# A change to a kernel

A Trainium2 kernel in raw Bass. Each change is traced through the code before it is run; then its result is given, and at the end why.

## The inputs

From the reference program:

~~~python
D_MODEL = 1024
BATCH = 1
SEQ = 512
DEPTH = 1
HEAD_DIM = 64
D_MIX = D_MODEL
D_CONV = D_MIX // 2
D_ATTN = D_MIX - D_CONV
N_HEADS = D_ATTN // HEAD_DIM
CONV_WIDTH = 3
DILATED_BRANCHES = ((128, 1), (512, 4), (2048, 16))
BLOCK = 128
D_FF = ((-(-8 * D_MODEL // 3) + 255) // 256) * 256
D_IN = 3 * D_CONV + 3 * D_ATTN
EPS = 1e-6
SSM_WIDTH = D_MODEL // 2
SSM_GROUP = 16
SSM_GROUPS = SSM_WIDTH // SSM_GROUP
SSM_STATE = 64
SSM_CHUNK_MAX = 512
DT_MIN = 1e-3
DT_MAX = 1e-1
ATTN_HEADS = 8
ATTN_WIDTH = ATTN_HEADS * HEAD_DIM
IDX_HEADS = 8
IDX_DIM = 64
IDX_SCALE = (IDX_HEADS * IDX_DIM) ** -0.5
TOPK_MAX = 256
Q_BLOCK = 128
RMS_EPS = 1e-6
IN_WIDTHS = (
    SSM_WIDTH,
    SSM_WIDTH,
    ATTN_WIDTH,
    HEAD_DIM,
    HEAD_DIM,
    ATTN_WIDTH,
    IDX_HEADS * IDX_DIM,
    IDX_DIM,
    IDX_HEADS,
    D_MODEL,
    D_MODEL,
)
IN_COLS = sum(IN_WIDTHS)
IN_SPLITS = tuple(int(s) for s in np.cumsum(IN_WIDTHS)[:-1])
_drawn_inputs = setup_inputs
def setup_inputs(seed=0):
    out = dict(first_inputs(seed))
    for name, value in second_inputs(seed + 1).items():
        if name != "x":
            out[name + "_2"] = value
    return out
def setup_inputs(seed=0):
    import zlib
    import numpy as np
    out = dict(_drawn_inputs(seed))
    spreads = {}
    factors = {'norm_g_2': 8.0,
     'b_mod_2': 8.0,
     'a_re_2': 64.0,
     'a_im_2': 64.0,
     'b_re_2': 64.0,
     'b_im_2': 64.0,
     'c_re_2': 64.0,
     'c_im_2': 64.0,
     'log_dt_2': 64.0,
     'b_glu_2': 57.596}
    for name, (base, spread) in spreads.items():
        noise = np.random.default_rng([zlib.crc32(name.encode()), seed]).standard_normal(out[name].shape)
        drawn = base * np.exp(spread * noise) if base else spread * noise
        out[name] = __import__('jax').numpy.asarray(drawn.astype(out[name].dtype))
    for name, factor in factors.items():
        out[name] = (out[name] * factor).astype(out[name].dtype)
    return out
~~~

## The kernel

This version passes the check below. Parts that the changes do not touch are left out, as marked.

~~~python
import concourse.bass as bass
from concourse import mybir
from contextlib import ExitStack
import numpy as np
F32 = mybir.dt.float32
F32R = mybir.dt.float32r
I32 = mybir.dt.int32
ALU = mybir.AluOpType
ACT = mybir.ActivationFunctionType
AX = mybir.AxisListType
P = 128
S = 512
TB = S // P
D = 1024
KD = D // P
HALF = D // 2
KH = HALF // P
HD = 64
NPAIR = 4
# ... lines 20 to 26 left out
IDX_SCALE = float((8 * 64) ** -0.5)
G2, NST, GP = 32, 64, 16
NCH = G2 * NST // P
# ... lines 30 to 40 left out
N_IX = N_KV + 2
N_S5 = N_IX + 2 * NPAIR
# ... lines 43 to 47 left out
OFF = [0, 512, 896, 1152, 1280]
V_GMIX, V_CONV, V_GCONV, V_GATT, V_GFFN, V_C, V_NG, V_BMOD, V_BGLU, V_DSK, V_FG, V_GQ, V_GK = \
    0, 8, 20, 24, 28, 36, 44, 52, 76, 84, 88, 96, 97
NV1 = 98
W_ARE, W_AIM, W_LDT = 0, 16, 32
NV2 = 48
C_ID, C_DG, C_BD, C_M1, C_END = 0, 128, 256, 384, 896
# ... lines 55 to 65 left out
class Steps:
    def __init__(self, eng, sem):
        self.eng, self.sem, self.base, self.k, self.i, self.per = eng, sem, 0, 0, None, 0
    def mark(self, ins):
        ins.then_inc(self.sem, 1)
        self.k += 1
        return self.k
    def need(self, k=None):
        k = self.k if k is None else k
        self.eng.wait_ge(self.sem, self.base + k if self.i is None else self.i * self.per + (self.base + k))
# ... lines 76 to 80 left out
def program(nc, io):
    (x, g_mix, w_in, conv_w, g_q, g_k, g_conv_out, g_attn_out, w_out, g_ffn, w_gate, w_up, w_down,
     c_2, norm_g_2, w_mod_2, b_mod_2, w_in_2, a_re_2, a_im_2, b_re_2, b_im_2, c_re_2, c_im_2,
     d_skip_2, log_dt_2, w_glu_2, b_glu_2, w_a_o_2, w_b_o_2, w_out_2, final_g_2, consts) = io[:-1]
    out = io[-1]
    e_dram = nc.dram_tensor("rotations", [NCH, P, 2, S], F32, kind="Internal").ap()
    with ExitStack() as ctx:
        base = (nc.sbuf_base + 63) // 64 * 64
        top = [base]
        def at(name, shape, dt=F32, off=None):
            size = 4 * int(np.prod(shape[1:]))
            if off is None:
                off = top[0]
                top[0] += (size + 31) // 32 * 32
            return nc.alloc_sbuf_tensor_at(name, shape, dt, offset=off)
        def sem(name):
            return ctx.enter_context(nc.semaphore(name))
        PB = [ctx.enter_context(nc.psum_tensor(f"bank{b}", [P, S], F32)) for b in range(8)]
        SB, TBANK, OB = (PB[4], PB[5]), (PB[6], PB[2]), PB[7]
        xT = at("xT", [P, KD, S])
        hH, hL = at("hH", [P, KD, S], F32R), at("hL", [P, KD, S], F32R)
# ... lines 102 to 104 left out
        cst = at("cst", [P, C_M1])
        vec, svec = at("vec", [P, NV1]), at("svec", [P, NV2])
        ones = at("ones", [P, P])
        epst = at("epst", [P, 1])
        csil, mod, gs = at("csil", [P, KD]), at("mod", [P, 3 * KD]), at("gs", [P, KD])
        mx, nmx, rs, rinv = (at(n, [P, 8]) for n in ("mx", "nmx", "rs", "rinv"))
        sm = at("sm", [P, 24])
        sp = at("sp", [P, 20, NCH])
        spi = at("spi", [P, NCH], I32)
        hbg, ldt = at("hbg", [P, KH]), at("ldt", [P, 2])
        m8 = at("m8", [P, 3, 8])
# ... lines 116 to 122 stand in the diff
            at(n, [P, S], F32, A0 + 2048 * j) for j, n in enumerate(names))
        cuP = at("cuP", [P, S + 2], F32, A0 + 2048 * 13)
        mixH, mixL = at("mixH", [P, KD, S], F32R, A0 + 32768), at("mixL", [P, KD, S], F32R, A0 + 49152)
        macc = at("macc", [P, 3 * D], F32, A0 + 65536)
        mraw = [at(f"mraw{s}", [P, D], F32, A0 + 77824 + 4096 * s) for s in range(2)]
        ssc, ssa = at("ssc", [P, S], F32, A0 + 86016), at("ssa", [P, S], F32, A0 + 88064)
        rc, ra = at("rc", [P, S], F32, A0), at("ra", [P, S], F32, A0 + 2048)
        nt1, nt2 = at("nt1", [P, S], F32, A0 + 4096), at("nt2", [P, S], F32, A0 + 6144)
        wo1, wo2 = at("wo1", [P, S], F32, A0 + 8192), at("wo2", [P, S], F32, A0 + 10240)
# ... lines 132 to 152 left out
        r1, gt, ut, sg, a32, sqx = (at(n, [P, S], F32, B0 + 26624 + 2048 * j) for j, n in
# ... lines 154 to 164 left out
        kvraw, kiraw = at("kvraw", [P, S], F32, B0), at("kiraw", [P, S], F32, B0 + 2048)
        xaS = at("xaS", [P, S], F32, B0 + 20480)
        mask1 = at("mask1", [P, S], F32, B0 + 40960)
        pw = at("pw", [P, 2, LEVELS, NCH], F32, B0 + 43008)
# ... lines 169 to 176 stand in the diff
        gfree = [sem(f"gfree{s}") for s in range(2)]
# ... lines 178 to 186 stand in the diff
        tr_mm, t_free, pv, o_free, yo_rdy = (sem(n) for n in ("tr_mm", "t_free", "pv", "o_free", "yo_rdy"))
        ssum, ssm, rr, nt_done = (sem(n) for n in ("ssum", "ssm", "rr", "nt_done"))
        x1_rdy, x1h, x1l = sem("x1_rdy"), sem("x1h"), sem("x1l")
        sg_rdy, a32_rdy, ah_rdy, a_done, dn_done = (sem(n) for n in ("sg_rdy", "a32_rdy", "ah_rdy", "a_done", "dn_done"))
        mod_mm, pw_rdy, e_out = sem("mod_mm"), sem("pw_rdy"), sem("e_out")
        sq2_rdy, sq2_used, h2f, h2h, h2_done = (sem(n) for n in ("sq2_rdy", "sq2_used", "h2f", "h2h", "h2_done"))
        trig_a, trig_r = sem("trig_a"), sem("trig_r")
        kdup, bd_rdy, s5_tr, s5_ev, bb_rdy, rot_rdy = (
            sem(n) for n in ("kdup", "bd_rdy", "s5_tr", "s5_ev", "bb_rdy", "rot_rdy"))
        kv_tr, kv_ev, ix_ready, relu_rdy, r_used = (sem(n) for n in ("kv_tr", "kv_ev", "ix_ready", "relu_rdy", "r_used"))
        xa_rdy, bu_done, bu_free, h_rdy, y_mm, y_free, yg_rdy, ya_h, ya_done = (
            sem(n) for n in ("xa_rdy", "bu_done", "bu_free", "h_rdy", "y_mm", "y_free", "yg_rdy", "ya_h", "ya_done"))
        e_full = [sem(f"e_full{s}") for s in range(2)]
        e_used = sem("e_used")
        th_rdy, y2h, y2_done, ybh, yb_done = (
            sem(n) for n in ("th_rdy", "y2h", "y2_done", "ybh", "yb_done"))
        mg_rdy, mgh, mg_done = sem("mg_rdy"), sem("mgh"), sem("mg_done")
        x3_rdy, xf_rdy, xf_tr, ot_done, fin = (sem(n) for n in ("x3_rdy", "xf_rdy", "xf_tr", "ot_done", "fin"))
        def wait(eng, s, v):
            if not (isinstance(v, int) and v <= 0):
                eng.wait_ge(s, v)
        class Slot:
            def __init__(self, first, j=0, per=0, i=0):
                c = first + j
                self.par = c % 2
                self.n = c + per * i if isinstance(i, int) else i * per + c
                self.half = c // 2 + per // 2 * i if isinstance(i, int) else i * (per // 2) + c // 2
                self.gf = self.half - (KF // 2 if c >= N_KV else 0)
            def next(self, k=2):
                s = Slot(0)
                s.par, s.n, s.half, s.gf = self.par, self.n + k, self.half + k // 2, self.gf + k // 2
                return s
# ... lines 219 to 221 left out
            eng.wait_ge(gfree[s.par], s.gf + 1)
        def blk(t, k):
            return t[:, k * P:(k + 1) * P]
# ... lines 225 to 232 stand in the diff
                wait(sp_, lo_done, s.n - 1)
                dst = raw[s.par][:].rearrange("p (k c) -> p k c", k=shape)[:, :, 0:width]
                sp_.dma_start(dst, src).then_inc(w_full[s.par], 16)
# ... lines 236 to 273 left out
            def at_(i, last):
                s = Slot(N_AT + 1, 0, 2, i)
                wait(sp_, lo_done, s.n - 1)
                for e in range(2):
                    dst = raw[s.par][:].rearrange("p (k e c) -> p k e c", k=KH, e=2)[:, :, e, :]
                    src = w_glu_2[0].rearrange("(k p) c -> p k c", p=P)[:, :, bass.ds(i * P + e * HALF, P)]
                    sp_.dma_start(dst, src).then_inc(glu_full if e else w_full[s.par], 16)
# ... lines 281 to 285 left out
            with sp_.Fori(0, KD // 2) as i:
                load(Slot(N_AB, 0, 2, i), cols(w_a_o_2, i * (2 * P), 2 * P), 2 * P, KH)
                load(Slot(N_AB, 1, 2, i), cols(w_b_o_2, i * (2 * P), 2 * P), 2 * P, KH)
            with sp_.Fori(0, KD // 2) as i:
                for s in range(2):
                    load(Slot(N_O2, s, 2, i), cols(w_out_2, i * (2 * P) + s * P))
            for t in range(TB):
                sp_.wait_ge(fin, t + 1)
                sp_.dma_start(out[0, t * P:(t + 1) * P, :], out_tok[:, t, :]).then_inc(out_done, 16)
            sp_.wait_ge(out_done, 16 * TB)
# ... lines 296 to 317 stand in the diff
                    pool.dma_start(mraw[m % 2][:], w_mod_2[0][bass.ds(i * (2 * P) + (m // 3) * P, P),
                                                             (m % 3) * D:(m % 3 + 1) * D]).then_inc(m_full[m % 2], 16)
            pool.wait_ge(pw_rdy, 1)
            pool.wait_ge(pv, 2 * NPAIR)
            st = Steps(pool, pstep)
            with pool.Fori(0, NCH // 2) as i:
# ... lines 324 to 347 left out
            for e, (b, c) in enumerate(((b_re_2, c_re_2), (b_im_2, c_im_2))):
                pool.dma_start(braw[:, e], b[0].rearrange("(s g) n p -> (g n) s p", g=2)).then_inc(s5_in, 16)
                pool.dma_start(craw[:, e], c[0].rearrange("(k g) p n -> (g p) k n", g=8)).then_inc(s5_in, 16)
            pool.wait_ge(s5_ev, 2)
            pool.wait_ge(s5_cv, 1)
# ... lines 353 to 359 left out
            def rotations(c, i):
                pool.wait_ge(e_used, i * 4 + (c + 1))
                src = e_dram[bass.ds(i * 4 + c, 1)] if not isinstance(i, int) else e_dram[i * 4 + c:i * 4 + c + 1]
                pool.dma_start(ebuf[c % 2][:], src.rearrange("a p e t -> (a p) e t")).then_inc(e_full[c % 2], 16)
# ... lines 364 to 388 left out
        def _(pe):
            mm = nc.tensor.matmul
            def transposes(dst, srcs, idn=ident):
                for t, src in enumerate(srcs):
                    m, kk = src.shape[1], src.shape[0]
                    ins = nc.tensor.transpose(dst[0:m, t * P:t * P + kk], src, idn[0:kk, 0:kk])
                return ins
            def products(s, terms):
                pe.wait_ge(lo_done, s.n + 1)
                for k, rh, rl, o, a, z in terms:
                    mm(o, blk(wH[s.par], k), rh, start=a, stop=False)
                    mm(o, blk(wH[s.par], k), rl, start=False, stop=False)
                    ins = mm(o, blk(wL[s.par], k), rh, start=False, stop=z)
                ins.then_inc(slot_used, 1)
            def project(s, m=P, each=None):
                wait(pe, gfree[s.par], s.gf)
                pe.wait_ge(lo_done, s.n + 1)
                o = PB[s.par][0:m, :]
                for k in range(KD):
                    a, b = wH[s.par][:, k * P:k * P + m], wL[s.par][:, k * P:k * P + m]
                    if each is not None:
                        pe.wait_ge(each, k + 1)
                    mm(o, a, hH[:, k, :], start=(k == 0), stop=False)
                    mm(o, a, hL[:, k, :], start=False, stop=False)
                    ins = mm(o, b, hH[:, k, :], start=False, stop=(k == KD - 1))
                ins.then_inc(slot_used, 1)
# ... lines 415 to 424 left out
            def attend(a, v, vcol):
# ... lines 426 to 431 left out
                wait(pe, o_free, a + 1)
                for hh in range(2):
                    r = slice(HD * hh, HD * hh + HD)
                    pe.wait_ge(t_free, a * 8 + (4 * hh + 4 + 2))
                    for kb in range(TB):
                        ins = mm(OB[r, P * kb:S], v[:, kb, vcol(hh)], pT[:, hh, OFF[kb]:OFF[kb + 1]],
                                 start=(kb == 0), stop=(kb == TB - 1), skip_group_check=True)
                    ins.then_inc(pv, 1)
# ... lines 440 to 459 stand in the diff
                for e, sq in enumerate((sqq, sqk)):
                    mm(SB[e][:], bdones, sq[:], start=True, stop=True).then_inc(ss_mm, 1)
            def mix(i, last):
                for j in range(3):
                    project(Slot(3, j, 6, i))
                freed(pe, Slot(2, 0, 6, i))
                transposes(PB[3], [vT[:, blkc(b)] for b in range(TB)]).then_inc(vtr, 1)
# ... lines 467 to 469 left out
                if not last:
                    qkv(6, i)
                pe.wait_ge(vt_done, i + 1)
# ... lines 473 to 479 stand in the diff
                mix(i, False)
            mix(NPAIR - 1, True)
            pe.wait_ge(ssum, 1)
            mm(PB[4][:], ones[:], ssc[:], start=True, stop=True).then_inc(ssm, 1)
            pe.wait_ge(ssum, 2)
            mm(PB[5][:], ones[:], ssa[:], start=True, stop=True).then_inc(ssm, 1)
            for c in range(3 * KD):
                ins = mm(PB[6][:, c:c + 1], macc[:, blkc(c)], ones[:, 0:1], start=True, stop=True)
            ins.then_inc(mod_mm, 1)
# ... lines 489 to 496 left out
            mm(PB[4][:], ones[:], ss1[:], start=True, stop=True).then_inc(ssm, 1)
# ... lines 498 to 501 left out
            def down(i, first, last):
                for s in range(2):
# ... lines 504 to 510 left out
                    for d in (range(KD) if not first or s else (2, 3, 4, 5, 6, 7, 0, 1)):
# ... lines 512 to 516 left out
                        ins = mm(PB[d][:], blk(wL[s], d), rh, start=False, stop=z, skip_group_check=True)
                        if z and d < KD - 1:
                            ins.then_inc(dn_done, 1)
                    ins.then_inc(slot_used, 1)
# ... lines 521 to 524 left out
            for d in range(KD):
                pe.wait_ge(sq2_rdy, d + 1)
                mm(PB[0][:], ones[:], (sqx, a32)[d % 2][:], start=(d == 0), stop=(d == KD - 1),
                   skip_group_check=True).then_inc(sq2_used, 1)
# ... lines 529 to 557 left out
            def y_out(j, c):
# ... lines 559 to 562 left out
                for e, h in enumerate(((hr0, hr1)[c % 2], (hi0, hi1)[c % 2])):
                    ins = mm(OB[:], cpS[:, c, e, :], h[:], start=False, stop=(c == 3 and e == 1), skip_group_check=True)
                ins.then_inc(y_mm, 1)
            def s5(j, last):
                pe.wait_ge(bb_rdy, j + 1)
                pe.wait_ge(xa_rdy, j + 1)
                for c in range(4):
                    pe.wait_ge(bu_free, j * 4 + (c + 1))
                    r = slice(32 * c, 32 * c + 32)
                    for e in range(2):
                        ins = mm((SB if c % 2 == 0 else TBANK)[e][:], bbS[r, e, :], xaS[r, :], start=True, stop=True)
# ... lines 574 to 604 left out
            pe.wait_ge(y2_done, KH)
            pe.wait_ge(yb_done, KH)
# ... lines 607 to 612 left out
            def to_tokens(i):
                for s in range(2):
                    pe.wait_ge(xf_rdy, i * 2 + (s + 1))
                    wait(pe, ot_done, i * 2 + 1)
                    transposes(TBANK[s], [(t3, t4)[s][:, blkc(b)] for b in range(TB)]).then_inc(xf_tr, 1)
# ... lines 618 to 625 left out
            for t in range(TB):
                ins = mm(PB[4][:, t:t + 1], gr[:, blkc(t)], ones[:, 0:1], start=True, stop=True)
            ins.then_inc(ssm, 1)
        @block.scalar
        def _(act):
            A = nc.scalar.activation
            def copy(o, i_, scale=1.0):
                return A(o, i_, ACT.Copy, scale=scale)
            def split_hi(s):
                act.wait_ge(w_full[s.par], s.half * 16 + 16)
                wait(act, slot_used, s.n - 1)
                copy(wH[s.par][:], raw[s.par][:]).then_inc(hi_done, 1)
            def used(s):
                act.wait_ge(slot_used, s.n + 1)
            def rsqrt(o, ps, scale, k, done):
                act.wait_ge(ssm, k)
                A(o, ps, ACT.Ln, bias=epst[:, 0:1], scale=scale).then_inc(astep, 1)
                a_n[0] += 1
                act.wait_ge(astep, a_n[0])
                A(o, o, ACT.Exp, scale=-0.5).then_inc(done, 1)
            a_n = [0]
# ... lines 647 to 669 stand in the diff
            def qkv(first, i, a):
                s = [Slot(first, j, 6, i) for j in range(3)]
                wait(act, qn_rdy, a)
                wait(act, ss_mm, a * 2)
                for sl, dst, sq in ((s[0], qraw, sqq), (s[1], kraw, sqk)):
                    used(sl)
                    copy(dst[:], PB[sl.par][:])
                    A(sq[:], PB[sl.par][:], ACT.Square).then_inc(gfree[sl.par], 1)
                    split_hi(sl.next())
                used(s[2])
                wait(act, vtr, a)
                copy(vT[:], PB[s[2].par][:]).then_inc(gfree[s[2].par], 1)
            def head_rsqrt(a):
                for e, r in enumerate((rq, rk)):
                    act.wait_ge(ss_mm, a * 2 + (e + 1))
                    A(r[:], SB[e][:], ACT.Ln, bias=epst[:, 0:1], scale=1.0 / HD).then_inc(ss_rd, 1)
                    act.wait_ge(ss_rd, a * 2 + (e + 1))
                    A(r[:], r[:], ACT.Exp, scale=-0.5).then_inc(rs_rdy, 1)
            def softmax(a):
                for hh in range(2):
                    act.wait_ge(nm, a * 2 + (hh + 1))
                    for b in range(TB):
                        c = 4 * hh + b
                        l = L[:, hh, CB[b]:CB[b + 1]]
                        ins = A(l, l, ACT.Exp, bias=nmx[:, c:c + 1], accum_out=rs[:, c:c + 1])
                    ins.then_inc(ex, 1)
            def p_evac(a):
                for hh in range(2):
                    for kb in range(TB):
                        act.wait_ge(tr_mm, a * 8 + (4 * hh + kb + 1))
                        n = S - P * kb
                        copy(pT[:, hh, OFF[kb]:OFF[kb + 1]], TBANK[kb % 2][:, 0:n]).then_inc(t_free, 1)
            def mix(i, last):
# ... lines 703 to 705 left out
                if not (isinstance(i, int) and i == 0):
                    wait(act, ych, i + 1)
                copy(u_s[:], PB[u.par][:]).then_inc(gfree[u.par], 1)
# ... lines 709 to 715 left out
                A(dyn(mixH, i), yc[:], ACT.Identity, scale=vec[:, bass.ds(i + V_GCONV, 1)]).then_inc(ych, 1)
# ... lines 717 to 791 left out
            with act.Fori(0, NPAIR) as i:
# ... lines 793 to 798 left out
                for hh in range(2):
                    for b in range(1, TB):
# ... lines 801 to 803 left out
                        A(relu_b[u % 2][:, 0:P * (b + 1)], SB[u % 2][:, 0:P * (b + 1)], ACT.Relu,
                          scale=IDX_SCALE).then_inc(relu_rdy, 1)
# ... lines 806 to 866 left out
            with act.Fori(0, KD // 2) as i:
# ... lines 868 to 871 left out
                for e in range(2):
                    act.wait_ge(mg_rdy, i * 2 + (e + 1))
                    copy(dyn(hH, i * 2 + e), dyn(tga, i * 2 + e), 0.5).then_inc(mgh, 1)
            def out2(i, last):
                for s in range(2):
# ... lines 877 to 883 left out
                    A((t3, t4)[s][:], dyn(xT, d), ACT.Identity, scale=vec[:, bass.ds(d + V_FG, 1)]).then_inc(xf_rdy, 1)
# ... lines 885 to 888 left out
            A(sm[:, 12:16], PB[4][:, 0:4], ACT.Ln, bias=epst[:, 0:1], scale=1.0 / D).then_inc(astep, 1)
            a_n[0] += 1
            act.wait_ge(astep, a_n[0])
            A(sm[:, 16:20], sm[:, 12:16], ACT.Exp, scale=-0.5).then_inc(rr, 1)
        @block.vector
        def _(dve):
            v = nc.vector
            TT, TS, STT = v.tensor_tensor, v.tensor_scalar, v.scalar_tensor_tensor
            MU, AD, SU = ALU.mult, ALU.add, ALU.subtract
# ... lines 898 to 903 left out
            def split_lo(s):
                dve.wait_ge(hi_done, s.n + 1)
                TT(wL[s.par][:], raw[s.par][:], wH[s.par][:].bitcast(F32), SU).then_inc(lo_done, 1)
            def used(s):
                dve.wait_ge(slot_used, s.n + 1)
            def newton(r, ss, scale, ta, tb):
                mark(TS(ta, ss, scale, EPS, MU, AD))
                mark(TT(tb, r, r, MU))
                need()
                mark(TT(tb, tb, ta, MU))
                need()
                mark(TS(tb, tb, -0.5, 1.5, MU, AD))
                need()
                return mark(TT(r, r, tb, MU))
            for s, n in ((sc_free, 2), (m_used, 3), (r_used, 3), (bu_free, 2), (e_used, 2), (h_rdy, 1), (ot_done, 1), (ya_done, 1)):
                for _ in range(n):
# ... lines 920 to 955 stand in the diff
                for f in fs:
                    need()
                    mark(f())
            MAGIC, PI, TWO_PI = 12582912.0, 3.1415925, 6.283185307179586
            LN2H, LN2L = 0.693359375, -2.12194440e-4
            def exp(dst, src):
                z, n, r, p = par(8), par(9), par(10), par(11)
                seq(lambda: TS(z, src, -87.0, 88.0, ALU.max, ALU.min),
                    lambda: TS(n, z, 1.4426950408889634, MAGIC, MU, AD),
                    lambda: TS(n, n, MAGIC, None, SU),
                    lambda: STT(r, n, -LN2H, z, MU, AD),
                    lambda: STT(r, n, -LN2L, r, MU, AD),
                    lambda: TS(p, r, 1 / 5040, None, MU))
                for c in (1 / 720, 1 / 120, 1 / 24, 1 / 6, 1 / 2, 1.0):
                    seq(lambda: STT(p, p, c, r, AD, MU))
                seq(lambda: TS(n, n, 127.0, None, AD),
                    lambda: v.tensor_copy(spi[:], n),
                    lambda: TS(spi[:], spi[:], 23, None, ALU.logical_shift_left),
# ... lines 974 to 979 stand in the diff
            C3 = TWO_PI - C1 - C2
            th, n, r, t = par(2), par(9), par(4), par(10)
            seq(lambda: TT(th, aim, par(0), MU),
                lambda: TS(n, th, 1 / TWO_PI, MAGIC, MU, AD),
                lambda: TS(n, n, MAGIC, None, SU),
                lambda: STT(th, n, -C1, th, MU, AD),
                lambda: STT(th, n, -C2, th, MU, AD),
                lambda: STT(th, n, -C3, th, MU, AD),
                lambda: TS(r, th, PI, -PI, ALU.min, ALU.max),
                lambda: TS(par(5), th, TWO_PI / 4, None, AD),
                lambda: TS(t, par(5), PI, -TWO_PI, ALU.is_gt, MU),
                lambda: TT(par(5), par(5), t, AD),
# ... lines 992 to 997 stand in the diff
            seq(lambda: TT(nr, par(1), cs, MU),
                lambda: TS(nr, nr, -1.0, None, AD),
                lambda: TT(ni, par(1), sn, MU),
# ... lines 1001 to 1006 left out
                lambda: TT(crr, crr, t, AD),
                lambda: TT(crr, crr, rd, MU),
                lambda: TT(cri, ni, are, MU),
# ... lines 1010 to 1015 stand in the diff
                c, s = pw[:, 0, k, :], pw[:, 1, k, :]
                need()
                mark(TT(par(9), c, s, SU))
                mark(TT(par(10), c, s, AD))
                need()
                mark(STT(pw[:, 1, k + 1, :], c, 2.0, s, MU, MU))
# ... lines 1022 to 1024 left out
            def qk_norm(a):
# ... lines 1026 to 1028 left out
                STT(kn[:], kraw[:], vec[:, V_GK:V_GK + 1], rk[:], MU, MU).then_inc(qn_rdy, 1)
            def score_max(a, masks):
                for hh in range(2):
# ... lines 1032 to 1038 left out
                    TS(nmx[:, 4 * hh:4 * hh + 4], mx[:, 4 * hh:4 * hh + 4], -1.0, None, MU).then_inc(nm, 1)
            def normalise(a):
                for hh in range(2):
# ... lines 1042 to 1044 left out
                    for b in range(TB):
                        l = L[:, hh, CB[b]:CB[b + 1]]
                        ins = TS(l, l, rinv[:, 4 * hh + b:4 * hh + b + 1], None, MU)
                    ins.then_inc(pn, 1)
            def mod_rows(i, ms):
                for m in ms:
                    dve.wait_ge(m_full[m % 2], i * 48 + 16 * (m // 2 + 1))
                    wait(dve, m_used, i * 6 + m + 1)
                    o = macc[:, (m % 3) * D:(m % 3 + 1) * D]
                    STT(o, mraw[m % 2][:], col(csil, i * 2 + m // 3), o, MU, AD).then_inc(m_used, 1)
            def mix(i, last):
# ... lines 1056 to 1062 left out
                TS(cv[:], cuP[:, 2:S + 2], col(vec, i + (V_CONV + 8)), None, MU).then_inc(gfree[gc.par], 1)
# ... lines 1064 to 1070 left out
                wait(dve, ych, i + 1)
# ... lines 1072 to 1079 left out
                if not last:
                    split_lo(Slot(3, 3, 6, i).next())
                    mod_rows(i, range(2, 4))
                    split_lo(Slot(3, 4, 6, i).next())
                    mod_rows(i, range(4, 6))
                    split_lo(Slot(3, 5, 6, i).next())
                else:
                    mod_rows(i, range(2, 6))
# ... lines 1088 to 1096 stand in the diff
                mix(i, False)
                st.leave(NPAIR - 1)
            mix(NPAIR - 1, True)
            need()
            v.memset(ss1[:], 0.0).then_inc(ssum, 1)
            v.memset(nt1[:], 0.0).then_inc(ssum, 1)
            dve.wait_ge(mod_mm, 1)
# ... lines 1104 to 1112 stand in the diff
                for s in range(2):
                    sl, d = Slot(N_WO, s, 2, i), i * 2 + s
                    used(sl)
                    mark(TT(wo1[:], PB[s][:], rc[:], MU))
                    TT(wo2[:], PB[2 + s][:], ra[:], MU).then_inc(gfree[s], 1)
                    need()
                    mark(TT(dyn(xT, d), dyn(xT, d), wo1[:], AD))
                    freed(dve, sl)
                    need()
                    TT(dyn(xT, d), dyn(xT, d), wo2[:], AD).then_inc(x1_rdy, 1)
                    split_lo(sl.next())
                    dve.wait_ge(x1h, d + 1)
                    mark(TT(ss1[:], ss1[:], sqx[:], AD))
                    STT(dyn(hL, d), dyn(xT, d), col(vec, d + V_GFFN), dyn(hH, d).bitcast(F32), MU, SU).then_inc(x1l, 1)
                    need()
                    mark(v.memset(m8[:, 0, 0:1], 0.0))
# ... lines 1129 to 1135 stand in the diff
                g_, u_ = Slot(N_FF, 0, 2, i), Slot(N_FF, 1, 2, i)
                used(g_)
                TT(gt[:], PB[0][:], r1[:], MU).then_inc(gfree[0], 1)
                split_lo(g_.next())
                used(u_)
                TT(ut[:], PB[1][:], r1[:], MU).then_inc(gfree[1], 1)
                split_lo(u_.next())
                dve.wait_ge(sg_rdy, i + 1)
                freed(dve, u_)
                TT(a32[:], sg[:], ut[:], MU).then_inc(a32_rdy, 1)
                dve.wait_ge(ah_rdy, i + 1)
                TT(dyn(aL, i), a32[:], dyn(aH, i).bitcast(F32), SU).then_inc(a_done, 1)
                mark(v.memset(m8[:, 0, 0:1], 0.0))
                st.leave(KF)
            with dve.Fori(0, KF // 2) as i:
                for s in range(2):
                    split_lo(Slot(N_DN, s, 2, i).next())
            for d in range(KD):
                if d < KD - 1:
                    dve.wait_ge(dn_done, d + 1)
                else:
                    dve.wait_ge(slot_used, N_DN + KF)
# ... lines 1158 to 1164 stand in the diff
                STT(hL[:, d, :], (sg, a32)[d % 2][:], mod[:, d:d + 1], hH[:, d, :].bitcast(F32), AD, SU
                    ).then_inc(h2_done, 1)
            for d in range(KD):
                wait(dve, h2_done, d - 1)
                STT((sg, a32)[d % 2][:], xT[:, d, :], gs[:, d:d + 1], r1[:], MU, MU).then_inc(h2f, 1)
# ... lines 1170 to 1172 left out
            dve.wait_ge(s5_in, 64)
            dve.wait_ge(e_out, 16 * NCH)
# ... lines 1175 to 1182 left out
            for g2 in range(2):
                r = slice(HD * g2, HD * g2 + HD)
                mark(TT(bdg[r, 0, :, GP * g2:GP * g2 + GP], tb_[0][r], tb_[1][r], SU))
                ins = TT(bdg[r, 1, :, GP * g2:GP * g2 + GP], tb_[2][r], tb_[3][r], AD)
            ins.then_inc(bd_rdy, 1)
            for k, (raw_, dst) in enumerate(((kvraw, kn), (kiraw, k2))):
                freed(dve, Slot(N_KV, k))
                v.tensor_copy(dst[0:HD, :], raw_[0:HD, :])
                v.tensor_copy(dst[HD:P, :], raw_[0:HD, :]).then_inc(kdup, 1)
                split_lo(Slot(N_KV, k).next())
            for e in range(2):
                dve.wait_ge(s5_tr, 3 + e)
                for g2 in range(2):
                    src = PB[4 + e][0:HD, :].rearrange("n (s g q) -> n s g q", g=2, q=GP)[:, :, g2, :]
                    ins = TS(cTt[HD * g2:HD * g2 + HD, e, :, GP * g2:GP * g2 + GP], src, (1.0, -1.0)[e], None, MU)
            ins.then_inc(s5_cv, 1)
# ... lines 1199 to 1201 left out
            with dve.Fori(0, NPAIR) as i:
                q, z = Slot(N_IX, 0, 2, i), Slot(N_IX, 1, 2, i)
                split_lo(q.next())
                for hh in range(2):
                    for b in range(1, TB):
                        u = 3 * hh + b - 1
                        dve.wait_ge(relu_rdy, i * 6 + (u + 1 + 2))
                        wait(dve, r_used, i * 6 + u + 1)
# ... lines 1210 to 1223 left out
            def take8(m):
                need(m)
                settled(dve)
                for b in range(3):
                    w = work[:, CB[b + 1]:CB[b + 2]]
                    mark(v.match_replace(w, m8[:, b, :], w, GONE))
            def gelu_low(j):
                dve.wait_ge(ya_h, j + 1)
# ... lines 1232 to 1238 stand in the diff
                    dve.wait_ge(bu_done, q + 1)
                    dve.wait_ge(e_full[c % 2], j * 32 + 16 * (c // 2 + 1))
                    dve.wait_ge(h_rdy, q + 1)
# ... lines 1242 to 1256 left out
                    need(a)
                    TT(t1[:], gr[:], co, MU)
                    need()
# ... lines 1260 to 1268 stand in the diff
            with dve.Fori(1, KH - 1) as j:
                st.enter(j - 1, S5_STEPS)
                s5(j, False)
                st.leave(KH - 2)
            s5(KH - 1, True)
            gelu_low(KH - 1)
# ... lines 1275 to 1283 left out
            def att(i, last):
# ... lines 1285 to 1291 left out
                STT(dyn(sza, i), thg[:], 1.0, dyn(sza, i), AD, MU).then_inc(gfree[1], 1)
                dve.wait_ge(y2h, i + 1)
                STT(dyn(y2L, i), dyn(sza, i), 0.5, dyn(y2H, i).bitcast(F32), MU, SU).then_inc(y2_done, 1)
# ... lines 1295 to 1301 left out
                STT(dyn(ybL, i), dyn(szb, i), 1.0, dyn(ybH, i).bitcast(F32), MU, SU).then_inc(yb_done, 1)
# ... lines 1303 to 1307 left out
            with dve.Fori(0, KD // 2) as i:
                st.enter(i, 3)
                for s, tg in enumerate((tga, tgb)):
# ... lines 1311 to 1313 left out
                    STT(dyn(tg, i * 2 + 1), dyn(tg, i * 2 + 1), 1.0, PB[s + 2][:], AD, MU).then_inc(gfree[s], 1)
# ... lines 1315 to 1320 left out
                for e in range(2):
                    d = i * 2 + e
                    dve.wait_ge(mgh, d + 1)
                    STT(dyn(hL, d), dyn(tga, d), 0.5, dyn(hH, d).bitcast(F32), MU, SU).then_inc(mg_done, 1)
# ... lines 1325 to 1328 left out
            def residual(i, j, last=False):
                sl, d, s = Slot(N_O2, j, 2, i), i * 2 + j, j % 2
                used(sl)
                STT(dyn(xT, d), PB[s][:], col(mod, d + 2 * KD), dyn(xT, d), MU, AD).then_inc(x3_rdy, 1)
# ... lines 1333 to 1352 left out
                st.leave(KD // 2 - 2)
            residual(KD // 2 - 1, 0, True)
            tokens(KD // 2 - 2)
# ... lines 1356 to 1362 stand in the diff
                TS(out_tok[:, t, :], out_tok[:, t, :], sm[:, 16 + t:17 + t], None, MU).then_inc(fin, 1)
_INS = ["x", "g_mix", "w_in", "conv_w", "g_q", "g_k", "g_conv_out", "g_attn_out", "w_out", "g_ffn", "w_gate", "w_up",
        "w_down", "c_2", "norm_g_2", "w_mod_2", "b_mod_2", "w_in_2", "a_re_2", "a_im_2", "b_re_2", "b_im_2", "c_re_2",
        "c_im_2", "d_skip_2", "log_dt_2", "w_glu_2", "b_glu_2", "w_a_o_2", "w_b_o_2", "w_out_2", "final_g_2"]
# ... lines 1367 to 1379 left out
~~~

## The check

Each version is built for the chip and then run in the instruction-level simulator with its race detector on. The run must end, and the outputs must be finite and agree with the reference within bounds. A version can fail by a data race, a semaphore race, a deadlock, NaN or inf, wrong values, a read of memory that it has not written, or a refusal by the build. The simulator fills memory that was never written with NaN and refuses most reads of bytes that still belong to an earlier tile. The race detector takes semaphore waits and drains, with what follows from them, as order. Queue order serves between TensorE's matmuls and transposes, except in the row-tile case below; on another engine it does not order a compute instruction's write after an earlier compute instruction's read, whatever the distance. It also counts as data races, when nothing orders them, two engines on one PSUM bank and 32-partition quadrant, reads included; two matmuls from different row tiles of one tiling mode into one bank and quadrant; and two Pool instructions in which different Q7 cores both read or both write the same 16 partitions, the cores being counted from each operand's start partition. A wait on an engine's compute instruction covers its earlier compute instructions. Most reads of SBUF or PSUM bytes last written under another tensor's name are refused, padding included.

## Change 1, to the kernel above

~~~diff
--- before.py
+++ after.py
@@ -116,7 +116,7 @@
         ident, diag, bdones = cst[:, C_ID:C_DG], cst[:, C_DG:C_BD], cst[:, C_BD:C_M1]
         A0 = top[0]
         aH, aL = at("aH", [P, KF, S], F32R, A0), at("aL", [P, KF, S], F32R, A0 + 4 * KF * S)
-        x_tok, xn_tok = at("x_tok", [P, TB, D], F32, A0), at("xn_tok", [P, TB, D], F32, A0 + 16384)
+        x_tok = at("x_tok", [P, TB, D], F32, A0)
         row1, row2 = at("row1", [P, P], F32, A0 + 32768), at("row2", [P, P], F32, A0 + 33280)
         names = ["qraw", "kraw", "vT", "u_s", "sqq", "sqk", "rq", "rk", "cv", "yc", "sqc", "yo", "sqa"]
         (qraw, kraw, vT, u_s, sqq, sqk, rq, rk, cv, yc, sqc, yo, sqa) = (
@@ -169,8 +169,9 @@
         vt2 = at("vt2", [P, TB, HD], F32, B0 + 43008)
         wtok = at("wtok", [P, TB, 8], F32, B0 + 44032)
         assert B0 + 44160 <= nc.sbuf_usable_end
-        x_in, cst_in, mask_in, glu_full, vec_in, s5_in, out_done = (
-            sem(n) for n in ("x_in", "cst_in", "mask_in", "glu_full", "vec_in", "s5_in", "out_done"))
+        x_in = [sem(f"x_in{t}") for t in range(TB)]
+        cst_in, mask_in, glu_full, vec_in, vecp_in, svec_in, s5_in, out_done = (
+            sem(n) for n in ("cst_in", "mask_in", "glu_full", "vec_in", "vecp_in", "svec_in", "s5_in", "out_done"))
         w_full = [sem(f"w_full{s}") for s in range(2)]
         hi_done, lo_done = sem("hi_done"), sem("lo_done")
         slot_used = sem("slot_used")
@@ -178,9 +179,10 @@
         m_full = [sem(f"m_full{s}") for s in range(2)]
         m_used = sem("m_used")
         vstep, astep, pstep = sem("vstep"), sem("astep"), sem("pstep")
-        pe_pre, pre_done, init_v, init_a = (sem(n) for n in ("pe_pre", "pre_done", "init_v", "init_a"))
-        ss0, r0d, xn_done, hin_done, vec_rdy, s5_cv = (
-            sem(n) for n in ("ss0", "r0d", "xn_done", "hin_done", "vec_rdy", "s5_cv"))
+        pe_pre, vec_cp, init_v, init_p = (sem(n) for n in ("pe_pre", "vec_cp", "init_v", "init_p"))
+        r0d, xt_mm, xt_done, sq0_rdy, sq0_used, h1f, h1h, h1_done, vec_rdy, s5_cv = (
+            sem(n) for n in ("r0d", "xt_mm", "xt_done", "sq0_rdy", "sq0_used", "h1f", "h1h", "h1_done", "vec_rdy",
+                             "s5_cv"))
         ss_mm, ss_rd, rs_rdy, qn_rdy = (sem(n) for n in ("ss_mm", "ss_rd", "rs_rdy", "qn_rdy"))
         vtr, vt_done, ych = sem("vtr"), sem("vt_done"), sem("ych")
         sc_ready, sc_free, nm, ex, pn = (sem(n) for n in ("sc_ready", "sc_free", "nm", "ex", "pn"))
@@ -225,8 +227,9 @@
         block = ctx.enter_context(nc.Block())
         @block.sync
         def _(sp_):
+            sp_.dma_start(cst[:], consts[:, 0:C_M1]).then_inc(cst_in, 16)
             for t in range(TB):
-                sp_.dma_start(x_tok[:, t, :], x[0, t * P:(t + 1) * P, :]).then_inc(x_in, 16)
+                sp_.dma_start(x_tok[:, t, :], x[0, t * P:(t + 1) * P, :]).then_inc(x_in[t], 16)
             def cols(w, c, n=P):
                 return w[0].rearrange("(k p) c -> p k c", p=P)[:, :, bass.ds(c, n)]
             def load(s, src, width=P, shape=KD):
@@ -296,22 +299,16 @@
         @block.gpsimd
         def _(pool):
             g = nc.gpsimd
-            pool.dma_start(cst[:], consts[:, 0:C_M1]).then_inc(cst_in, 16)
-            pool.dma_start(mask1[:], consts[:, C_M1:C_END]).then_inc(mask_in, 16)
-            rows = [(g_mix, V_GMIX, 8), (g_conv_out, V_GCONV, 4), (g_attn_out, V_GATT, 4), (g_ffn, V_GFFN, 8),
-                    (c_2, V_C, 8), (norm_g_2, V_NG, 8), (b_mod_2, V_BMOD, 24), (b_glu_2, V_BGLU, 8),
-                    (d_skip_2, V_DSK, 4)]
-            for v, r, n in rows:
-                pool.dma_start(row1[r:r + n, :], v.rearrange("a (n p) -> (a n) p", p=P)).then_inc(vec_in, 16)
             pool.dma_start(row1[V_CONV:V_CONV + 12, :],
-                           conv_w.rearrange("a w (n p) -> (a w n) p", p=P)).then_inc(vec_in, 16)
-            pool.dma_start(row1[V_FG:V_FG + 8, :], final_g_2.rearrange("(n p) -> n p", p=P)).then_inc(vec_in, 16)
+                           conv_w.rearrange("a w (n p) -> (a w n) p", p=P)).then_inc(vecp_in, 16)
+            pool.dma_start(row1[V_FG:V_FG + 8, :], final_g_2.rearrange("(n p) -> n p", p=P)).then_inc(vecp_in, 16)
             for r, v in ((V_GQ, g_q), (V_GK, g_k)):
                 for e in range(2):
-                    pool.dma_start(row1[r:r + 1, e * HD:(e + 1) * HD], v).then_inc(vec_in, 16)
-            for r, v in ((W_ARE, a_re_2), (W_AIM, a_im_2)):
-                pool.dma_start(row2[r:r + NCH, :], v[0].rearrange("(s g) n -> s (g n)", g=2)).then_inc(vec_in, 16)
-            pool.dma_start(ldt[W_LDT:W_LDT + NCH, :], log_dt_2[0].rearrange("(s g) -> s g", g=2)).then_inc(vec_in, 16)
+                    pool.dma_start(row1[r:r + 1, e * HD:(e + 1) * HD], v).then_inc(vecp_in, 16)
+            pool.dma_start(mask1[:], consts[:, C_M1:C_END]).then_inc(mask_in, 16)
+            g.memset(macc[:], 0.0)
+            g.memset(ssc[:], 0.0)
+            g.memset(ssa[:], 0.0).then_inc(init_p, 1)
             with pool.Fori(0, NPAIR) as i:
                 for m in range(6):
                     pool.wait_ge(m_used, i * 6 + (m + 2))
@@ -440,20 +437,28 @@
             for s in (y_mm, y_mm, ix_ready, xf_tr):
                 pe.nop().then_inc(s, 1)
             pe.wait_ge(cst_in, 16)
-            pe.wait_ge(vec_in, 16 * 18)
+            pe.wait_ge(svec_in, 16 * 3)
             pe.wait_ge(r0d, 1)
-            nc.tensor.transpose(PB[6][:, 0:NV1], row1[0:NV1, :], ident[0:NV1, 0:NV1]).then_inc(pe_pre, 1)
             nc.tensor.transpose(PB[7][:, 0:NV2], row2[0:NV2, :], ident[0:NV2, 0:NV2]).then_inc(pe_pre, 1)
-            for f in range(2 * KD):
-                src = xn_tok if f < KD else x_tok
-                if f == 0:
-                    pe.wait_ge(xn_done, 1)
-                wait(pe, pre_done, f - 1)
-                transposes(PB[f % 2], [src[:, t, (f % KD) * P:(f % KD) * P + P] for t in range(TB)]).then_inc(pe_pre, 1)
-            pe.wait_ge(pre_done, 2 * KD)
-            def qkv(first, i):
+            for t in range(TB):
+                pe.wait_ge(x_in[t], 16)
+                for k in range(KD):
+                    if t == 0 and k == 6:
+                        pe.wait_ge(vec_in, 16 * 9)
+                        pe.wait_ge(vecp_in, 16 * 6)
+                        nc.tensor.transpose(PB[6][:, 0:NV1], row1[0:NV1, :], ident[0:NV1, 0:NV1]).then_inc(pe_pre, 1)
+                        pe.wait_ge(vec_cp, 2)
+                    ins = transposes(PB[k][:, t * P:(t + 1) * P], [x_tok[:, t, k * P:(k + 1) * P]])
+                    if t == TB - 1:
+                        ins.then_inc(xt_mm, 1)
+            for k in range(KD):
+                pe.wait_ge(xt_done, k + 1)
+                pe.wait_ge(sq0_rdy, k + 1)
+                mm(PB[0][:], ones[:], (sqx, a32)[k % 2][:], start=(k == 0), stop=(k == KD - 1),
+                   skip_group_check=True).then_inc(sq0_used, 1)
+            def qkv(first, i, each=None):
                 for j in range(3):
-                    project(Slot(first, j, 6, i))
+                    project(Slot(first, j, 6, i), each=None if j else each)
             def head_sums(a, ks):
                 freed(pe, ks)
                 pe.wait_ge(sc_free, a * 8 + 2)
@@ -473,7 +478,7 @@
                 attend(i, vtok, lambda hh: slice(HD * hh, HD * hh + HD))
                 if not last:
                     head_sums(i + 1, Slot(7, 0, 6, i))
-            qkv(0, 0)
+            qkv(0, 0, h1_done)
             freed(pe, Slot(0, 2))
             head_sums(0, Slot(1))
             with pe.Fori(0, NPAIR - 1) as i:
@@ -647,23 +652,30 @@
             def load_set(n):
                 nc.scalar.add_instruction(mybir.InstLoadActFuncSet(
                     name=nc.get_next_instruction_name(), act_func_set_id=n, ins=[], outs=[]))
+            for r, v in ((W_ARE, a_re_2), (W_AIM, a_im_2)):
+                act.dma_start(row2[r:r + NCH, :], v[0].rearrange("(s g) n -> s (g n)", g=2)).then_inc(svec_in, 16)
+            act.dma_start(ldt[W_LDT:W_LDT + NCH, :], log_dt_2[0].rearrange("(s g) -> s g", g=2)).then_inc(svec_in, 16)
+            for v, r, n in [(g_mix, V_GMIX, 8), (g_conv_out, V_GCONV, 4), (g_attn_out, V_GATT, 4), (g_ffn, V_GFFN, 8),
+                            (c_2, V_C, 8), (norm_g_2, V_NG, 8), (b_mod_2, V_BMOD, 24), (b_glu_2, V_BGLU, 8),
+                            (d_skip_2, V_DSK, 4)]:
+                act.dma_start(row1[r:r + n, :], v.rearrange("a (n p) -> (a n) p", p=P)).then_inc(vec_in, 16)
+            load_set(6)
+            for k in range(KD):
+                act.wait_ge(xt_mm, k + 1)
+                wait(act, sq0_used, k - 1)
+                A((sqx, a32)[k % 2][:], PB[k][:], ACT.Square).then_inc(sq0_rdy, 1)
+            split_hi(Slot(0))
             act.wait_ge(init_v, 1)
-            act.wait_ge(x_in, 16 * TB)
-            for t in range(TB):
-                ins = A(xn_tok[:, t, :], x_tok[:, t, :], ACT.Square, accum_out=sm[:, t:t + 1])
-            ins.then_inc(astep, 1)
+            act.wait_ge(sq0_used, KD)
+            A(r1[:], PB[0][:], ACT.Ln, bias=epst[:, 0:1], scale=1.0 / D).then_inc(astep, 1)
             a_n[0] += 1
             act.wait_ge(astep, a_n[0])
-            A(sm[:, 4:8], sm[:, 0:4], ACT.Ln, bias=epst[:, 0:1], scale=1.0 / D).then_inc(astep, 1)
-            a_n[0] += 1
-            act.wait_ge(astep, a_n[0])
-            A(sm[:, 8:12], sm[:, 4:8], ACT.Exp, scale=-0.5).then_inc(ss0, 1)
-            split_hi(Slot(0))
+            A(r1[:], r1[:], ACT.Exp, scale=-0.5).then_inc(rr, 1)
             split_hi(Slot(1))
+            for k in range(KD):
+                act.wait_ge(h1f, k + 1)
+                copy(hH[:, k, :], (sg, a32)[k % 2][:]).then_inc(h1h, 1)
             act.wait_ge(vec_rdy, 1)
-            for k in range(KD):
-                act.wait_ge(pe_pre, 2 + k + 1)
-                A(hH[:, k, :], PB[k % 2][:], ACT.Identity, scale=vec[:, V_GMIX + k:V_GMIX + k + 1]).then_inc(hin_done, 1)
             A(csil[:], vec[:, V_C:V_C + KD], ACT.Silu).then_inc(trig_a, 1)
             act.wait_ge(trig_r, 1)
             A(sp[:, 6:8, :], sp[:, 4:6, :], ACT.Sin).then_inc(trig_a, 1)
@@ -920,36 +932,14 @@
                     dve.nop().then_inc(s, 1)
             v.memset(epst[:], EPS).then_inc(init_v, 1)
             v.memset(ones[:], 1.0)
-            v.memset(macc[:], 0.0)
-            v.memset(ssc[:], 0.0)
-            m_init = mark(v.memset(ssa[:], 0.0))
-            dve.wait_ge(vec_in, 16 * 18)
+            mark(v.memset(cuP[:, 0:2], 0.0))
+            dve.wait_ge(svec_in, 16 * 3)
             for e in range(2):
                 ins = v.tensor_copy(row2[32:48, e * HD:(e + 1) * HD], ldt[32:48, e:e + 1].broadcast_to([NCH, HD]))
             ins.then_inc(r0d, 1)
-            dve.wait_ge(ss0, 1)
-            need(newton(sm[:, 8:12], sm[:, 0:4], 1.0 / D, sm[:, 12:16], sm[:, 16:20]))
-            for t in range(TB):
-                ins = TS(xn_tok[:, t, :], x_tok[:, t, :], sm[:, 8 + t:9 + t], None, MU)
-            ins.then_inc(xn_done, 1)
-            dve.wait_ge(pe_pre, 2)
-            v.tensor_copy(vec[:], PB[6][:, 0:NV1])
-            ins = v.tensor_copy(svec[:], PB[7][:, 0:NV2])
-            mark(ins)
-            need()
-            mark(TS(hbg[:], vec[:, V_BGLU + KH:V_BGLU + 2 * KH], 0.5, None, MU))
-            TS(vec[:, V_GQ:V_GQ + 1], vec[:, V_GQ:V_GQ + 1], HD ** -0.5, None, MU).then_inc(vec_rdy, 1)
-            split_lo(Slot(0))
-            for k in range(KD):
-                dve.wait_ge(pe_pre, 2 + k + 1)
-                dve.wait_ge(hin_done, k + 1)
-                STT(hL[:, k, :], PB[k % 2][:], vec[:, V_GMIX + k:V_GMIX + k + 1], hH[:, k, :].bitcast(F32),
-                    MU, SU).then_inc(pre_done, 1)
-            for k in range(KD):
-                dve.wait_ge(pe_pre, 2 + KD + k + 1)
-                v.tensor_copy(xT[:, k, :], PB[k % 2][:]).then_inc(pre_done, 1)
-            split_lo(Slot(1))
-            mark(v.memset(cuP[:, 0:2], 0.0))
+            dve.wait_ge(pe_pre, 1)
+            v.tensor_copy(svec[:], PB[7][:, 0:NV2]).then_inc(vec_cp, 1)
+            dve.wait_ge(vec_cp, 1)
             def par(k):
                 return sp[:, k, :]
             def seq(*fs):
@@ -974,6 +964,8 @@
                     lambda: STT(dst, p, 1.0, spi[:].bitcast(F32), AD, MU))
             are, aim = svec[:, 0:NCH], svec[:, NCH:2 * NCH]
             exp(par(0), svec[:, 2 * NCH:3 * NCH])
+            dve.wait_ge(pe_pre, 2)
+            v.tensor_copy(vec[:], PB[6][:, 0:NV1]).then_inc(vec_cp, 1)
             seq(lambda: TT(par(12), are, par(0), MU))
             exp(par(1), par(12))
             C1, C2 = 6.28125, 1.93500518798828125e-3
@@ -992,6 +984,24 @@
                 lambda: TS(par(5), par(5), PI, -PI, ALU.min, ALU.max))
             need()
             v.tensor_copy(par(3), par(5)).then_inc(trig_r, 1)
+            mark(TS(hbg[:], vec[:, V_BGLU + KH:V_BGLU + 2 * KH], 0.5, None, MU))
+            TS(vec[:, V_GQ:V_GQ + 1], vec[:, V_GQ:V_GQ + 1], HD ** -0.5, None, MU).then_inc(vec_rdy, 1)
+            for k in range(KD):
+                dve.wait_ge(xt_mm, k + 1)
+                v.tensor_copy(xT[:, k, :], PB[k][:]).then_inc(xt_done, 1)
+            split_lo(Slot(0))
+            dve.wait_ge(rr, 1)
+            need(newton(r1[:], PB[0][:], 1.0 / D, gt[:], ut[:]))
+            def h1_low(k):
+                dve.wait_ge(h1h, k + 1)
+                TT(hL[:, k, :], (sg, a32)[k % 2][:], hH[:, k, :].bitcast(F32), SU).then_inc(h1_done, 1)
+            for k in range(KD):
+                wait(dve, h1_done, k - 1)
+                STT((sg, a32)[k % 2][:], xT[:, k, :], vec[:, V_GMIX + k:V_GMIX + k + 1], r1[:], MU, MU).then_inc(h1f, 1)
+                if k:
+                    h1_low(k - 1)
+            h1_low(KD - 1)
+            split_lo(Slot(1))
             dve.wait_ge(trig_a, 2)
             sn, cs = par(6), par(7)
             nr, ni, den, rd, crr, cri = (par(k) for k in (12, 13, 14, 8, 15, 16))
@@ -1010,6 +1020,7 @@
                 lambda: TT(t, nr, aim, MU),
                 lambda: TT(cri, cri, t, SU),
                 lambda: TT(cri, cri, rd, MU))
+            split_lo(Slot(0).next())
             mark(v.tensor_copy(pw[:, 0, 0, :], cs))
             mark(v.tensor_copy(pw[:, 1, 0, :], sn))
             for k in range(LEVELS - 1):
@@ -1088,9 +1099,8 @@
                 dve.wait_ge(o_free, i + 2)
                 mark(TT(ssa[:], ssa[:], sqa[:], AD))
                 mark(STT(dyn(mixL, i + KH), yo[:], col(vec, i + V_GATT), dyn(mixH, i + KH).bitcast(F32), MU, SU))
-            need(m_init)
-            dve.wait_ge(trig_a, 1)
-            for j in range(3):
+            dve.wait_ge(init_p, 1)
+            for j in range(1, 3):
                 split_lo(Slot(0, j).next())
             with dve.Fori(0, NPAIR - 1) as i:
                 st.enter(i, MIX_STEPS)
@@ -1104,9 +1114,9 @@
             mark(TT(mod[:], PB[6][:, 0:3 * KD], vec[:, V_BMOD:V_BMOD + 3 * KD], AD))
             need()
             mark(STT(gs[:], mod[:, KD:2 * KD], 1.0, vec[:, V_NG:V_NG + KD], AD, MU))
-            dve.wait_ge(rr, 1)
+            dve.wait_ge(rr, 2)
             need(newton(rc[:], PB[4][:], 1.0 / HALF, nt1[:], nt2[:]))
-            dve.wait_ge(rr, 2)
+            dve.wait_ge(rr, 3)
             need(newton(ra[:], PB[5][:], 1.0 / HALF, nt1[:], nt2[:]))
             with dve.Fori(0, KD // 2) as i:
                 st.enter(i, 8)
@@ -1129,7 +1139,7 @@
                 st.leave(KD // 2)
             need()
             v.memset(m8[:, 0, 0:1], 0.0).then_inc(ssum, 1)
-            dve.wait_ge(rr, 3)
+            dve.wait_ge(rr, 4)
             need(newton(r1[:], PB[4][:], 1.0 / D, gt[:], ut[:]))
             with dve.Fori(0, KF) as i:
                 st.enter(i, 1)
@@ -1158,7 +1168,7 @@
                 TT(xT[:, d, :], xT[:, d, :], PB[d][:], AD).then_inc(x1_rdy, 1)
             v.memset(cTt[:], 0.0)
             mark(v.memset(bdg[:], 0.0))
-            dve.wait_ge(rr, 4)
+            dve.wait_ge(rr, 5)
             need(newton(r1[:], PB[0][:], 1.0 / D, gt[:], ut[:]))
             def h2_low(d):
                 dve.wait_ge(h2h, d + 1)
@@ -1232,7 +1242,6 @@
                 STT(dyn(yaL, j), yg[:], 1.0, dyn(yaH, j).bitcast(F32), MU, SU).then_inc(ya_done, 1)
             def s5(j, last):
                 for c in range(4):
-                    split_lo(Slot(N_S5 + 1, c, 6, j).next())
                     q = j * 4 + c
                     br, bi = (b[:] for b in (SB if c % 2 == 0 else TBANK))
                     co, si = ebuf[c % 2][:, 0, :], ebuf[c % 2][:, 1, :]
@@ -1260,9 +1269,10 @@
                     TT(t2[:], gi[:], si, MU)
                     TT(t3[:], gr[:], si, MU)
                     TT(t4[:], gi[:], co, MU).then_inc(e_used, 1)
+                    split_lo(Slot(N_S5 + 1, c, 6, j).next())
+                    take8(m)
                     if c == 3 and not last:
                         split_lo(Slot(N_S5 + 1, 4, 6, j).next())
-                    take8(m)
                 split_lo(Slot(N_S5 + 1, 4 if last else 5, 6, j).next())
             split_lo(Slot(N_S5).next())
             s5(0, False)
@@ -1356,7 +1366,7 @@
             residual(KD // 2 - 1, 1, True)
             tokens(KD // 2 - 1)
             v.memset(m8[:, 0, 0:1], 0.0).then_inc(ssum, 1)
-            dve.wait_ge(rr, 5)
+            dve.wait_ge(rr, 6)
             dve.wait_ge(ot_done, KD + 1)
             need(newton(sm[:, 16:20], PB[4][:, 0:4], 1.0 / D, sm[:, 12:16], sm[:, 8:12]))
             for t in range(TB):
~~~

### Trace

1. Hunks in order.
- xn_tok is dropped; x_tok stays at A0.
- x_in becomes four semaphores; vecp_in and svec_in are added.
- pre_done, init_a, ss0, xn_done and hin_done go; vec_cp, init_p, xt_mm, xt_done, sq0_rdy, sq0_used, h1f, h1h and h1_done come.
- SP loads cst first, then x_tok[t] on x_in[t].
- Pool issues six row1 DMAs and the mask, then memsets macc, ssc and ssa.
- PE transposes row2 to PB[7], row1 to PB[6] and x_tok to PB[0..7], then sums squares into PB[0]; project waits on h1_done.
- ACT issues row2, ldt and row1 DMAs, squares PB[k] into sqx/a32, makes r1, and copies sg/a32 to hH.
- DVE loses three memsets and the old prologue; it copies svec early and vec later.
- DVE copies PB[k] to xT, runs newton on r1, writes hL, and moves split_lo calls.
- rr thresholds rise by one; in s5, split_lo moves before take8.

2. Addresses. x_tok fills A0..A0+16384. cuP starts at A0+26624 and ends at A0+28680. row1 is at A0+32768 and row2 at A0+33280. With xn_tok gone, the early `mark(v.memset(cuP[:, 0:2], 0.0))` touches nobody's live bytes. macc starts at A0+65536, ssc at A0+86016 and ssa at A0+88064, clear of x_tok. Pool may memset SBUF, and DVE waits `init_p` before its mix work. Closed.

3. DMA counts. svec_in gets 2+1 = 3 DMAs, and both PE and DVE wait 48. vec_in gets 9, waited at 144. vecp_in gets 1+1+4 = 6, waited at 96. Each wait asks for the full count, so no partial arrival can meet it. The row1 rows are disjoint: the nine ACT vectors, V_CONV 20..31, V_FG 88..95, and rows 96 and 97. All 98 rows are written. Closed.

4. PB[7] and PB[6] at the start. Is a bank reused while DVE reads it? PE writes PB[7] (pe_pre 1); DVE waits 1, copies svec and sets vec_cp 1. In t=0, PE writes banks 0 to 5, and at k=6 transposes row1 into PB[6] (pe_pre 2). It then stops at `pe.wait_ge(vec_cp, 2)`. DVE reads PB[6] after pe_pre 2 and raises vec_cp to 2. Only then do x blocks go to banks 6 and 7. DVE needs nothing later from PE to get there, so there is no cycle. Closed.

5. Transposes of x. For t=0, block k goes to PB[k] columns 0:128; for t=3, to 384:512 with xt_mm k+1. Each overwrites and nothing accumulates, so clearing the bank's bits does no harm. The TensorE queue order serves between these writes. xt_mm = k+1 covers all four blocks of bank k. Values are right.

6. Readers of bank k after xt_mm. Two engines read it:
ACT: `act.wait_ge(xt_mm, k + 1)`, `wait(act, sq0_used, k - 1)`, `A((sqx, a32)[k % 2][:], PB[k][:], ACT.Square)`.
DVE: `dve.wait_ge(xt_mm, k + 1)`, `v.tensor_copy(xT[:, k, :], PB[k][:]).then_inc(xt_done, 1)`.
Does anything order one against the other?
- k=0: ACT waits xt_mm 1 and nothing else. DVE waits xt_mm 1. Before this copy, DVE has waited svec_in, pe_pre 1 and 2, vec_cp and its own steps. None of those is raised by ACT compute, and PE raised pe_pre before any Square. ACT has waited nothing from DVE beyond what xt_mm implies (vec_cp 2). Copy(0) and Square(0) are unordered.
- k=1: ACT's second wait is on 0 and is skipped. Unordered too.
- k=4: ACT waits sq0_used 3, so product 2 is done, which needed xt_done 3. That orders Square(4) after copies 0 to 2, not copy 4. In the other direction, copy 4 waits only xt_mm 5.
- k=7: ACT waits sq0_used 6, hence xt_done 6; copy 7 is number 8. Unordered.

7. Could a join elsewhere serve? PE waits both `xt_done` and `sq0_rdy` before product k, which orders both readers before PE rewrites PB[0], but not the readers with each other. The removed code had `dve.wait_ge(hin_done, k + 1)` before DVE read a bank that ACT also read; the new xT loop has no counterpart. DVE's first wait on ACT's data is `split_lo(Slot(0))` after the loop. The omitted lines 898 to 903 define helpers before the prologue; the printed run from the memsets through trigonometry to this loop shows no ACT wait.

8. Does the pair count? Both touch all 128 partitions of PB[k], so the same bank in all four quadrants. The Trainium skill's page on PSUM says that ScalarE read against VectorE read on one bank and quadrant raises the collision, and the check counts reads. The long DVE trigonometry may separate the first pair in time, but a delay is not a semaphore order.

9. Remaining places: the r1 path. PB[0] accumulates products 0 to 7 and ACT waits sq0_used 8. Its Exp raises rr to 1, then DVE's newton reads PB[0]. Ordered. The buffers a32 and sqx were finished by PE, which sq0_used 8 covers. `ones` was written before xt_done, and epst is covered by init_v.

10. The h1 loop. At k=2, STT rewrites the buffer of k=0 after `wait(dve, h1_done, 1)`, and h1_low(0) had waited h1h 1. At k=7 it waits h1_done 6, covering k=5. PE waits h1_done k+1 per chunk, and 8 are raised. hH was copied before hL through h1h. vec's copy precedes this and is covered by later need() waits. Closed.

11. Deadlock and counts. ACT reaches Silu after its eight hH copies, which need only DVE's h1f. DVE waits trig_a 2 after h1, so there is no cycle. rr gains one at the front, and the waits 2 to 6 follow. The moved s5 splits need hi_done. All ACT lines feeding that wait are not printed, so it gives no finding.

12. Weighing. Values and counts appear sound. The Square and copy on PB[0], repeated for every k, have no order in any schedule, and they come in the prologue before any other candidate. The forecast is a PSUM bank race between ACT and DVE reads.

Verdict before the run: it fails with a data race (chance of passing: 8 in 100).

### Result

The version failed with a data race.

~~~text
PsumBankConflict: PSUM bank conflict (core 0): DVE READ(bank0) and the earlier Activation READ(bank0) both use PSUM bank 0, partitions 0-31, and nothing orders them: the earlier instruction is Activation instruction #13 and engine DVE is only synchronized with Activation instructions through #0.
Prior Instruction I-3187 : ACT Activation wait:S[xt_mm]>=1 out=[dt.float32@sqx_140_set:[[512, 128], [1, 512]]] in=[dt.float32@bank0_set:[[512, 128], [1, 512]], 0, 1, 0] func=ActivationFunctionType.Square  update:S[sq0_rdy]++1
Current Instruction I-4333 : DVE TensorCopy wait:S[xt_mm]>=1 out=[dt.float32@xT_49_set:[[4096, 128], [1, 512]]] in=[dt.float32@bank0_set:[[512, 128], [1, 512]]]  update:S[xt_done]++1
~~~

## Trying a fix

Step 6 found this fault: DVE I-4333 is copy 0 of bank0 to xT, Activation I-3187 is Square 0 of bank0, and both wait only for xt_mm 1. The repair can order the two readers, and has to do so for every k. Making the DVE copy wait for sq0_rdy k + 1 restores what hin_done gave.

~~~diff
--- before.py
+++ after.py
@@ -989,4 +989,5 @@
             for k in range(KD):
                 dve.wait_ge(xt_mm, k + 1)
+                dve.wait_ge(sq0_rdy, k + 1)
                 v.tensor_copy(xT[:, k, :], PB[k][:]).then_inc(xt_done, 1)
             split_lo(Slot(0))
~~~

Each Square raises sq0_rdy, so copy k now follows Square k on every bank. Square k waits sq0_used k - 1, which needs only copies 0 to k - 2, so the new wait closes no cycle. PE still waits for both readers before it rewrites PB[0], and no count changes. The remaining risk is a second fault in the reordered prologue, the Pool memsets or the moved splits, some of which rest on left-out lines. The traced r1 and h1 paths look ordered. Chance of passing: 84 in 100.

The patched version failed with a data race.

~~~text
RaceCondition: Single-core race (core 0)
READ(mask1_166) without proper synchronization with prior op WRITE(mask1_166) that updates mask_in to 16, but this READ only waited on mask_in >= 0. The prior op is SDMA packets on SWDGE queue 0 (qPoolDynamic) engines 0,1,2,3,4,5,6,7,8,9,10,11,12,13,14,15 (#6 on engine 0).
Prior Instruction I-522 :  PL DMACopy out=[dt.float32@mask1_166_set:[[512, 128], [1, 512]]] in=[dt.float32@in_constants_dram_set+384:[[896, 128], [1, 512]]] queue=qPoolDynamic mode=Copy oob_is_err=True cce_op=AluOpType.bypass single_packet=False ant_dge_precooked=False  update:S[mask_in]+=16
[cut]
~~~

### A second try, on top of the first

The first fault is gone; another that it hid shows. I-522 is Pool's DMA of mask1, which raises mask_in to 16; the READ, whose instruction is cut, waited for mask_in >= 0, so for none of it. Before the change this DMA stood on Pool's queue ahead of the vec_in DMAs, and the full wait of 16 * 18 on the later ones likely covered it. The change puts it after the six vecp_in DMAs, so the wait of 96 no longer covers it. The reader is likely in or beside score_max, in left-out lines. A repair needs mask_in 16 ordered before every reader. A Pool wait ahead of init_p serves: DVE waits init_p before its mix, and PE's project of slot 3 needs lo_done 4, which comes after it. The moved cst load is covered: PE waits cst_in before pe_pre and xt_mm.

~~~diff
--- before.py
+++ after.py
@@ -309,4 +309,5 @@
             g.memset(macc[:], 0.0)
             g.memset(ssc[:], 0.0)
+            pool.wait_ge(mask_in, 16)
             g.memset(ssa[:], 0.0).then_inc(init_p, 1)
             with pool.Fori(0, NPAIR) as i:
~~~

Pool now raises init_p only after all 16 increments of mask_in, so the mask has landed before DVE begins its mix and, through lo_done, before PE projects slot 3. The DMA waits on nothing that Pool holds, so no cycle arises, and no count changes. The risk is a reader in left-out lines that runs before init_p, or a further dependence that the old vec_in wait carried. The printed prologue shows neither, so a pass is likely. Chance of passing: 85 in 100.

The patched version passed the check.

The run confirms that both races are gone in the simulator; the patched version was not run on a chip. Both waits cure real gaps. Copy k gives up overlapping Square k, and `init_p` now waits for the mask DMA. An ACT wait for `xt_done` k + 1 before each Square would also order the first pair. Placing the mask wait relied on a reader guessed in left-out lines. No run tested that hunk without the first.

## Why change 1 failed

The check's rule decides the first fault: two engines on one PSUM bank and quadrant conflict, reads included. The Trainium skill's PSUM page measured ScalarE-read with VectorE-read as raising PSUM_COLLISION and giving wrong data, so on a chip the reads can return wrong data where the two overlap. Whether they overlap here was not tried.

The removed prologue had `dve.wait_ge(hin_done, k + 1)` before DVE read a bank that ACT had read, and ACT did not read the x transposes that DVE copied to `xT`.

The second fault's rule is that a read of bytes loaded by DMA must be ordered after that DMA's writes, for example by its own full completion count, or by the full count of a later DMA of the same queue whose increments come from the same DMA engines, since each increment lands only after the earlier writes of its engine. A wait on DMAs issued earlier in one queue does not cover a later DMA.

The trace in hindsight. Step 6 decided the first fault, with steps 7 and 8. The trace missed the second. Step 1 noted the mask after the six row1 DMAs, but step 3 checked the counts of `svec_in`, `vec_in` and `vecp_in` and closed without asking what still ordered the reads of `mask1`.

Step 3 is also false in "V_CONV 20..31": `V_CONV` is 8 with 12 rows, so 8..19; 20 is `V_GCONV`. The total of 98 rows stands. Step 1 misstates the s5 hunk in "split_lo moves before take8": the split of each c was already ahead of `take8(m)` and moves from the top of the loop body to just before it, while the extra split for `c == 3` moves from before `take8(m)` to after it.

Step 7 set aside the left-out helper lines 898 to 903; the first message, with DVE synchronized with Activation only through #0, settles that no ACT wait hid there. Step 11 left the moved s5 splits open because the ACT lines feeding `hi_done` are not printed; the failing runs do not settle them, though the patched version, where they stay moved, met no such fault in the simulator.

To carry over. When a change lets ScalarE and VectorE both read one PSUM bank after the same matmul or transpose semaphore, look for an order between the two reads, direct or through another engine, unless they are in different quadrants; a later wait on both by TensorE does not order them. When a change reorders DMAs in a queue, also ask which loads had been covered only by a wait on later ones.
